# A change to a kernel

A Trainium2 kernel in raw Bass. Each change is traced through the code before it is run; then its result is given, and at the end why.

## The inputs

From the reference program:

~~~python
D_MODEL = 1024
BATCH = 1
SEQ = 256
DEPTH = 2
PLE_DIM = 256
R_HEADS = 4
R_DK = 64
R_DV = 128
R_CHUNK = 128
ROPE_BASE = 10000.0
M_HEADS = 4
M_DK = 64
M_DV = 128
M_CHUNK = 64
M_CONV = 4
AB_MIX = R_HEADS * R_DV + M_HEADS * M_DV
AB_SIZES = (R_HEADS * R_DK, R_HEADS * R_DK, R_HEADS * R_DV, R_HEADS * R_DV,
            M_HEADS * M_DK, M_HEADS * M_DK, M_HEADS * M_DV, M_HEADS * M_DV,
            M_HEADS, M_HEADS)
AB_COLS = sum(AB_SIZES)
N_HEADS = 16
N_KV_GROUPS = 2
HEAD_DIM = 64
CMP_BLOCK = 32
CMP_STRIDE = 16
CMP_HIDDEN = 256
SLC_BLOCK = 64
N_SELECT = 16
WINDOW = 512
Q_BLOCK = 128
NSA_SIZES = (N_HEADS * HEAD_DIM,) + (N_KV_GROUPS * HEAD_DIM,) * 6 + (N_HEADS * 3,)
NSA_COLS = sum(NSA_SIZES)
D_FF = 2816
FFN_CONV = 3
NEG = -1e30
BIG = 1e30
EPS = 1e-6
GRID_W = 64
CTX_LEN = 256
N_EVEN = (DEPTH + 1) // 2
N_ODD = DEPTH // 2
FOURIER_GROUPS = 4
FOURIER_GROUP_DIM = 128
FOURIER_WIDTH = FOURIER_GROUPS * FOURIER_GROUP_DIM
CONV_GROUPS = 4
CONV_WIDTH = 512
def setup_inputs(seed=0):
    out = dict(first_inputs(seed))
    for name, value in second_inputs(seed + 1).items():
        if name != "x":
            out[name + "_2"] = value
    return out
def setup_inputs(seed=0):
    import zlib
    import numpy as np
    out = dict(_drawn_inputs(seed))
    spreads = {}
    factors = {'ab_conv_b': 4.736,
     'ab_ret_norm_g': 5.344,
     'ab_ig_b': 8.0,
     'ab_m_norm_g': 5.768,
     'nsa_norm_g': 7.436,
     'nsa_q_norm_g': 8.0,
     'nsa_k_norm_g': 8.0,
     'nsa_cmp_pos_k': 8.0,
     'nsa_gate_b': 6.603,
     'ffn_norm_g': 2.882,
     'ffn_conv_b': 4.158,
     'ple_norm_g': 4.304,
     'ple_gate_norm_g': 8.0,
     'ctx_2': 13.323,
     'b_mod_2': 5.339,
     'norm_mix_g_2': 7.407,
     'norm_ffn_g_2': 36.559,
     'q_norm_g_2': 64.0,
     'k_norm_g_2': 64.0,
     'sink_logit_2': 8.0,
     'b_router_g_2': 57.612,
     'b_router_e_2': 64.0,
     'nsa_cmp_pos_v': 5.985,
     'c_ctx_2': 2.701}
    for name, (base, spread) in spreads.items():
        noise = np.random.default_rng([zlib.crc32(name.encode()), seed]).standard_normal(out[name].shape)
        drawn = base * np.exp(spread * noise) if base else spread * noise
        out[name] = __import__('jax').numpy.asarray(drawn.astype(out[name].dtype))
    for name, factor in factors.items():
        out[name] = (out[name] * factor).astype(out[name].dtype)
    return out
~~~

## The kernel

This version passes the check below. Parts that the changes do not touch are left out, as marked.

~~~python
from contextlib import ExitStack
import numpy as np
import concourse.bass as bass
from concourse import mybir
F32 = mybir.dt.float32
I32 = mybir.dt.int32
U32 = mybir.dt.uint32
ALU = mybir.AluOpType
ACT = mybir.ActivationFunctionType
AXX = mybir.AxisListType.X
P = 128
D = 1024
T = 256
KC = D // P
# ... lines 15 to 18 left out
NC_CMP = (T - 32) // 16 + 1
NE = 32
# ... lines 21 to 25 left out
def constant_table():
    entries = []
    def add(name, a):
        a = np.asarray(a, np.float64)
        full = np.zeros((P, a.shape[1]))
        full[:a.shape[0]] = a
        entries.append((name, full))
    i = np.arange(P)
    add("ident", np.eye(P))
    add("eps", np.full((P, 1), EPS))
    add("ones", np.ones((P, T)))
# ... lines 37 to 48 left out
    inv = 10000.0 ** (-np.arange(32) / 32.0)
    inv16 = 10000.0 ** (-np.arange(16) / 16.0)
    t = np.arange(T)
    ang = (t[:, None].astype(np.float32) * inv.astype(np.float32)[None, :]).astype(np.float64)
    ax = np.stack([(t // 64)[:, None] * inv16, (t % 64)[:, None] * inv16], 1).reshape(T, 32)
    for j in range(2):
        r = slice(j * P, (j + 1) * P)
# ... lines 56 to 59 left out
        valid = (16 * np.arange(NC_CMP) + 31)[None, :] <= t[r][:, None]
# ... lines 61 to 63 left out
        add(f"band{j}", np.concatenate([band, np.zeros((P, T))], 1))
        w = 2 * np.pi * np.outer(t[r], t) / T
        add(f"dft{j}", np.concatenate([np.cos(w[:, 0:P + 1]), np.sin(w[:, 1:P])], 1) / np.sqrt(T))
    w = 2 * np.pi * np.outer(i, i) / P
    add("dft_cos", np.cos(w) / np.sqrt(P))
    add("dft_nsin", -np.sin(w) / np.sqrt(P))
# ... lines 70 to 75 stand in the diff
    slot = (rank % 16) * 4 + 2 * ((rank >> 5 ^ rank >> 3) & 1) + ((rank >> 4 ^ rank >> 2) & 1)
    add("number_in_slot", np.broadcast_to(np.argsort(slot) + 1, (P, CAP)))
    add("token", i[:, None] + P * np.arange(4)[None, :] - NO_TOKEN)
    late = ("ident", "eps", "ones", "up_to", "iota", "number_in_slot", "token", "axcos0", "axsin0", "band0", "axcos1", "axsin1", "band1")
# ... lines 80 to 88 left out
    return np.concatenate([full for _, full in entries], 1).astype(np.float32), at
# ... lines 90 to 92 left out
def kp(v):
    return v.reshape(-1, P).T
# ... lines 95 to 98 left out
def param_table(x):
# ... lines 100 to 111 left out
    items += [(f"pos{n}", x[f"nsa_cmp_pos_{n}"][0].reshape(16, P).T) for n in "kv"]
# ... lines 113 to 128 left out
class Progress:
    def __init__(self, name, sem, eng, table):
        self.name, self.sem, self.eng, self.table, self.n = name, sem, eng, table, 0
    def step(self, instr, *keys):
        instr.then_inc(self.sem, 1)
        self.n += 1
        for k in keys:
            assert (self.name, k) not in self.table or self.table[self.name, k] == self.n, k
            self.table[self.name, k] = self.n
        return instr
    def settle(self):
        self.eng.wait_ge(self.sem, self.n)
def build_program(nc, a, out, table, PARAM_AT, stop=None):
    ctx = ExitStack()
    with ctx:
# ... lines 144 to 148 left out
        HTF = sb("normed_t", KC * 512)[:, :]
        HT = HTF.rearrange("p (k t) -> p k t", k=KC)
        XS = sb("scaled", 2 * D)[:, :].rearrange("p (t d) -> p t d", t=2)
        ring = sb("ring", RING * 4096)
        CST = sb("consts", CONST_AT["decay0"][0] + 7760)
        Z = sb("arena", 12288)
# ... lines 155 to 159 left out
        PS = ctx.enter_context(nc.psum_tensor("psum", [P, 8, 512], F32))
        slots = [ring[:, i * 4096:(i + 1) * 4096] for i in range(RING)]
        sems = {n: sem(f"{n}_done") for n in ("pe", "act", "dve", "pool")}
# ... lines 163 to 167 left out
        AB_DEAD = CONST_AT["decay0"][0]
        def cst(name, rows=P):
            o, n = CONST_AT[name]
            return CST[0:rows, o:o + n]
        ident = cst("ident")
        def upto(who, key):
            return table.get((who, key), 1)
        def wait(eng, who, key):
            eng.wait_ge(sems[who], upto(who, key))
        def prm(name, rows=P):
            o, n = PARAM_AT[name]
            return PRM[0:rows, o:o + n]
# ... lines 180 to 293 left out
        def freed(eng, tile):
            wait(eng, "dve" if tile.startswith("mod") else "pe", tile + ".used")
        def load_tile(sp, name, parts):
            if owner_of[name]:
                freed(sp, owner_of[name])
            for view, src in parts:
                sp.dma_start(view(W(name)), src).then_inc(ring_sem[slot_of[name]], 16)
        class Tensor:
# ... lines 302 to 305 left out
            def take(self, b, who, key):
                if b in self.banks:
                    wait(self.eng, *self.banks[b])
                self.banks[b] = (who, key)
# ... lines 310 to 313 left out
            def weights(self, name):
                self.eng.wait_ge(ring_sem[slot_of[name]], need[name])
                return W(name)
# ... lines 317 to 356 left out
        def norm_dve(dv, p, name, tiles, g, shift=None, scaled=()):
# ... lines 358 to 362 left out
        def norm_columns(dv, p, name, tiles, g, shift=None):
            for t in tiles:
                for hf in range(1 if (name, t) in SHARED else 2):
# ... lines 366 to 375 left out
                    src = PS[:, norm_bank(name, t, hf), :].rearrange("p (k t) -> p k t", k=4)
# ... lines 377 to 395 left out
        def rows(te, name, t, bank, reader, n=512, c0=0, src=None, tag=None, last=False, kc=KC, k0=0, within=(-1, None)):
# ... lines 397 to 401 left out
            src = HT if src is None else src
# ... lines 403 to 617 left out
        def ab_dve(dv, p):
# ... lines 619 to 711 left out
            src = lambda t, j: PS[:, ((3, 4), (6, 7))[j][t], 0:258].rearrange("p (h e) -> p h e", h=2)
# ... lines 713 to 762 left out
        def mod_sum(te, i, v):
            te.eng.wait_ge(sems["dve"], upto("dve", f"mod{i}.{2 * v + 1}.used"))
# ... lines 765 to 802 left out
        DOWN_BANK = {1: 6, 2: 7, 7: 4, 4: 5, 6: 1, 5: 2, 3: 0}
# ... lines 804 to 807 left out
        DOWN_T = [[XS0, XS1, two_of(Z[:, 11264:12288])],
# ... lines 809 to 819 left out
        DOWN_LEFT = {1: hidden_at(0, 0), 2: hidden_at(1, 0), 3: sum_at(3), 4: hidden_at(1, 1), 5: sum_at(0), 6: sum_at(1), 7: sum_at(2)}
        DOWN_RIGHT = {1: weight_at(0, 0), 2: weight_at(1, 0), 3: weight_at(1, 1), 4: total_at(2), 5: weight_at(0, 1), 6: total_at(0), 7: total_at(1)}
        def ffn_pe(te, i):
# ... lines 823 to 828 left out
            def product(which, pairs, key=None):
                b, left, right = DOWN_BANK[which], DOWN_LEFT[which], DOWN_RIGHT[which]
# ... lines 831 to 836 left out
            def down(d):
                te.weights(f"ffn{i}.down{d}")
                for j in (2 * d, 2 * d + 1):
# ... lines 840 to 846 left out
                    if first:
                        pe.wait_ge(sems["dve"], upto("dve", f"ffn{i}.s{d}"))
                        pe.wait_ge(sems["dve"], upto("dve", f"ffn{i}.t1.{d}"))
# ... lines 850 to 854 left out
                    if first:
                        pe.wait_ge(sems["dve"], upto("dve", f"ffn{i}.t4.{d}"))
# ... lines 857 to 864 left out
            def down_last():
# ... lines 866 to 871 left out
                for d in (4, 5):
                    pe.wait_ge(sems["dve"], upto("dve", f"ffn{i}.s{d}"))
                    pe.wait_ge(sems["dve"], upto("dve", f"ffn{i}.t4.{d}"))
# ... lines 875 to 929 left out
        def ffn_dve(dv, p, i):
# ... lines 931 to 943 left out
            def hidden_sums(d):
                n = 2 if d < 5 else 1
                a = lambda k, t: GT[:, 4 * d + k:4 * d + 2 * n:2, P * t:P * t + P]
                s1, s2, s3, s4 = [DOWN_S[d % 2][x][:, 0:n] for x in range(4)]
                if d >= 2:
                    dv.wait_ge(sems["pe"], upto("pe", f"ffn{i}.down{d - 2}.used"))
                p.settle()
                p.step(dv.tensor_tensor(s1, a(0, 1), a(1, 1), ALU.add))
                p.step(dv.tensor_tensor(s3, a(0, 0), a(0, 1), ALU.subtract))
                p.settle()
                p.step(dv.tensor_tensor(s2, s1, a(0, 0), ALU.subtract))
                p.settle()
                p.step(dv.tensor_tensor(s4, a(1, 0), s2, ALU.subtract), f"ffn{i}.s{d}")
            def weight_sums(d, halves=(0, 1)):
                name = f"ffn{i}.down{d}"
                dv.wait_ge(ring_sem[slot_of[name]], need[name])
                if d >= 2:
                    dv.wait_ge(sems["pe"], upto("pe", f"ffn{i}.down{d - 2}.used"))
                n = 2 if d < 5 else 1
                w = W(name)[:, 0:2 * n * D].rearrange("p (j c h a n) -> p j c h a n", j=n, c=2, h=2, a=2)
                w11, w12, w21, w22 = w[:, :, 0, 0], w[:, :, 0, 1], w[:, :, 1, 0], w[:, :, 1, 1]
                t2, t3, t4 = DOWN_T[d]
# ... lines 966 to 995 left out
            dv.wait_ge(sems["pe"], upto("pe", f"ffn{i}.up10.used"))
# ... lines 997 to 1009 left out
            def done(which):
                dv.wait_ge(sems["pe"], upto("pe", f"ffn{i}.p{which}"))
# ... lines 1012 to 1037 left out
        def emb_turn(te, i):
# ... lines 1039 to 1041 left out
            for t in range(2):
                for k in range(2):
                    m = pe.transpose(PS[:, (7, 0)[i], 256 * k + P * t:256 * k + P * t + P], ptok[:, t, P * k:P * k + P], ident)
            p.step(m, f"ple{i}.ptr")
        def emb_product(te, i, t):
            pe, p = te.eng, te.p
            pe.wait_ge(sems["act"], upto("act", f"ple{i}.pt"))
            w2 = te.weights(f"ple{i}.w")[:, 0:2048].rearrange("p (k n) -> p k n", k=2)
            for n in range(2):
                te.take(4 + 2 * t + n, "dve", f"ple{i}.e{t}")
                for k in range(2):
                    m = pe.matmul(PS[:, 4 + 2 * t + n, :], PT[:, k, P * t:P * t + P], w2[:, k, 512 * n:512 * n + 512],
                                  start=(k == 0), stop=(k == 1))
            p.step(m, f"ple{i}.e.t{t}", *([f"ple{i}.w.used"] if t == 1 else []))
# ... lines 1056 to 1090 left out
        def ple_dve(dv, p, i):
# ... lines 1092 to 1096 left out
            for t in range(2):
                for n in range(2):
# ... lines 1099 to 1104 left out
                    c = slice(512 * n, 512 * n + 512)
# ... lines 1106 to 1113 left out
        NQ = Z[:, 0:2048].rearrange("p (t n) -> p t n", t=2)
        NQT = Z[:, 2048:4096].rearrange("p (c t) -> p c t", c=8)
        NK = Z[:, 4096:5120].rearrange("p (t a g u e) -> p t a g u e", t=2, a=2, g=2, u=2)
        NB = [Z[:, o:o + 1024].rearrange("p (u n) -> p u n", u=2) for o in (0, 1024, 4096)]
        NV = Z[:, 5120:5632].rearrange("p (t a g e) -> p t a g e", t=2, a=2, g=2)
        NKT = Z[:, 5632:6656].rearrange("p (c t) -> p c t", c=4)
# ... lines 1120 to 1131 stand in the diff
        GTS = Z[:, 11574:11670].rearrange("p (t n) -> p t n", t=2)
        NMX = Z[:, 11670:11734]
        NSUM = Z[:, 11734:11798]
        NGS = Z[:, 11798:11862]
# ... lines 1136 to 1138 left out
        QA = {(t, h): HT[:, 4 * h:4 * h + 4, P * t:P * t + P] for t in range(2) for h in range(2)}
        QS = {i: block4(XS[:, (i - 1) // 2, 512 * ((i - 1) % 2):512 * ((i - 1) % 2) + 512]) for i in (1, 2, 3, 4)}
        QT = {2: block4(Z[:, 2048:4096]), 3: block4(Z[:, 4096:6144]), 4: block4(CST[:, AB_DEAD:AB_DEAD + 2048])}
        QU = Z[:, 9558:10070]
        QW = Z[:, 10070:10582]
        QBANK = {1: 0, 2: 0, 6: 1, 5: 2, 3: 3, 7: 1, 4: 2}
        QSUM = lambda n, t: NQ[:, t, 512 * n:512 * n + 512]
        def query_blocks():
            w0, w1 = [W(f"nsa.q{n}").rearrange("p (k n) -> p k n", k=8) for n in range(2)]
            return w0[:, 0:4], w1[:, 0:4], w0[:, 4:8], w1[:, 4:8]
# ... lines 1149 to 1156 stand in the diff
            def gates(t):
                w = te.weights("nsa.c")[:, 2304:2688].rearrange("p (k n) -> p k n", k=8)
                if t == 0:
                    te.take(4, "dve", "nsa.gb")
                pe.wait_ge(sems["dve"], upto("dve", f"n.nsa.ht{t}"))
                for k in range(KC):
# ... lines 1163 to 1183 stand in the diff
                te.take(b, "dve", f"nsa.qt{n}{t}")
                for c in range(4):
                    m = pe.transpose(PS[:, b, P * c:P * c + P], NQ[:, t, 512 * n + P * c:512 * n + P * c + P], ident)
                p.step(m, f"nsa.qtr{n}{t}")
            def key_turn(t):
                pe.wait_ge(sems["dve"], upto("dve", f"nsa.kn{t}"))
                te.take(4 + 2 * t, "dve", f"nsa.kt{t}")
                for c in range(4):
                    m = pe.transpose(PS[:, 4 + 2 * t, P * c:P * c + P], NK[:, t, c // 2, c % 2].rearrange("p u e -> p (u e)"), ident)
# ... lines 1193 to 1200 left out
            def weights_turn(t):
                pe.wait_ge(sems["dve"], upto("dve", f"nsa.cp{t}"))
                te.take(2 + t, "dve", f"nsa.pct{t}")
                for g in range(2):
                    m = pe.transpose(PS[0:120, 2 + t, P * g:P * g + P], SC[:, t, 8 * g:8 * g + 8, :].rearrange("p h n -> p (h n)"), ident)
# ... lines 1206 to 1210 left out
            te.weights("nsa.q0")
            te.take(0, "dve", "nsa.qn00")
            pe.wait_ge(sems["dve"], upto("dve", "n.nsa.ht0"))
            query(1, QA[0, 0], w11)
            norm_pe(te, "n.nsa", (1,))
            gates(0)
# ... lines 1217 to 1262 stand in the diff
            query_turn(0, 0)
            query_turn(1, 0)
            query_turn(1, 1)
            pe.wait_ge(sems["dve"], upto("dve", "nsa.vc"))
            te.take(7, "dve", "nsa.vb")
            for g in range(2):
                m = pe.matmul(PS[0:120, 7, 64 * g:64 * g + 64], cst("cmp_rep", NC_CMP), VC[:, g, :], start=True, stop=True)
# ... lines 1270 to 1276 left out
            for t in range(2):
                rows(te, "nsa.s", t, 4 + t, ("dve", f"nsa.kn{t}"), last=t == 1, within=(5 if t else -1, turns))
# ... lines 1279 to 1289 left out
            for w in range(n + 2):
# ... lines 1291 to 1302 left out
                if 1 <= w < n + 1:
                    v = w - 1
                    t, c = HEADS2[v]
                    for u in range(2):
                        pe.wait_ge(sems["act"], upto("act", f"nsa.e{v}{u}"))
                        te.take(4 + u, ("dve", "act")[u], f"nsa.pt{v}{u}")
                        for j in range(2 * (t + 1)):
                            m = pe.transpose(PS[:, 4 + u, P * j:P * j + P], NB[v % 3][:, u, P * j:P * j + P], ident)
                        p.step(m, f"nsa.ptr{v}{u}")
                if w >= 2:
# ... lines 1313 to 1315 left out
                    if v % 4 == 3:
                        pe.wait_ge(sems["dve"], upto("dve", f"nsa.gs{gi}"))
                        for a_ in range(2):
                            b = 2 * ((w + 1) % 2) + a_
                            te.take(b, "act", f"nsa.bc{gi}{a_}")
                            for j in range(4):
                                for u in range(2):
                                    q = 16 * gi + 8 * a_ + 2 * j + u
                                    m = pe.matmul(PS[64 * u:64 * u + 64, b, P * j:P * j + P], NGS[:, q:q + 1].to_broadcast([P, 64]), ident,
# ... lines 1325 to 1337 left out
            for t in range(2):
                pe.wait_ge(sems["dve"], upto("dve", f"nsa.y{2 * t + 1}"))
                for n in range(2):
                    rows(te, f"nsa.out{n}", t, 4 + 2 * t + n, ("dve", f"nsa.res{n}{t}"), src=YH, last=t == 1,
                         within={(1, 0): (0, lambda: emb_turn(te, 1)), (1, 1): (0, lambda: norm_pe(te, "n.ffn1", (0,)))}.get((t, n), (-1, None)))
        def nsa_act(ac, p, after):
            def squares(src, key, cols=512, rows_=P):
                p.settle()
                p.step(ac.activation(NSQ[0:rows_, 0, 0:cols], src[0:rows_, 0:cols], ACT.Square), key + ".sq")
# ... lines 1347 to 1349 left out
            def queries(n, t):
# ... lines 1351 to 1354 left out
                squares(QSUM(n, t) if n or t else PS[:, 0, :], f"nsa.q{n}{t}")
                root(f"nsa.q{n}{t}", 16 * (2 * n + t), 8)
            ac.wait_ge(sems["pe"], upto("pe", "nsa.p1"))
            p.step(ac.activation(QU, PS[:, 0, :], ACT.Copy), "nsa.v")
            queries(0, 0)
            ac.wait_ge(sems["dve"], upto("dve", "nsa.gb"))
            p.step(ac.activation(GTS, GTS, ACT.Sigmoid), "nsa.gates")
# ... lines 1362 to 1368 stand in the diff
            queries(1, 1)
            queries(0, 1)
            for t in range(2):
                ac.wait_ge(sems["dve"], upto("dve", f"nsa.sub{t}"))
# ... lines 1373 to 1378 left out
            for w in range(n + 2):
                for u in range(2):
# ... lines 1381 to 1388 left out
                    if u == 0 and 0 <= v < n:
# ... lines 1390 to 1393 left out
                        p.step(ac.activation(NPT[v % 2][:, 1, 0:2 * L], PS[:, 5, 0:2 * L], ACT.Copy), f"nsa.pt{v}1")
                if w >= 2 and (w - 2) % 4 == 3:
                    gi = (w - 2) // 4
                    if gi:
                        ac.wait_ge(sems["dve"], upto("dve", f"nsa.y{gi - 1}"))
                    for a_ in range(2):
                        ac.wait_ge(sems["pe"], upto("pe", f"nsa.bcp{gi}{a_}"))
# ... lines 1401 to 1406 stand in the diff
                s = NST[0:rows_, o:o + ng]
                p.step(dv.tensor_reduce(s, src.rearrange("p (h e) -> p h e", h=ng), AXX, ALU.add))
                p.settle()
# ... lines 1410 to 1413 left out
            def scale_query(n, t, s):
                dv.wait_ge(sems["act"], upto("act", f"nsa.q{n}{t}.rs"))
                p.step(dv.tensor_tensor(NQ[:, t, 512 * n:512 * n + 512].rearrange("p (h e) -> p h e", h=8),
                                        (QSUM(n, t) if n or t else PS[:, 0, :]).rearrange("p (h e) -> p h e", h=8),
                                        s.unsqueeze(2).to_broadcast([P, 8, 64]), ALU.mult), f"nsa.qn{n}{t}")
            def query_copy(n, t):
                dv.wait_ge(sems["pe"], upto("pe", f"nsa.qtr{n}{t}"))
                p.step(dv.tensor_scalar(NQT[:, 4 * n:4 * n + 4, P * t:P * t + P], PS[:, 2 * t + n, :].rearrange("p (c t) -> p c t", c=4),
                                        prm("nsa_qg"), 0.125, ALU.mult, ALU.mult), f"nsa.qt{n}{t}")
            def scale_keys(t, s):
                dv.wait_ge(sems["act"], upto("act", f"nsa.k{t}.rs"))
                s = s.rearrange("p (a j g) -> p a j g", a=2, j=2)
                src = PS[:, 4 + t, :].rearrange("p (a j g e) -> p a j g e", a=2, j=2, g=2)
                for a_ in range(2):
                    for u in range(2):
                        p.step(dv.tensor_tensor(NK[:, t, a_, :, u, :], src[:, a_, 0], s[:, a_, 0].unsqueeze(2).to_broadcast([P, 2, 64]),
                                                ALU.mult))
                p.step(dv.tensor_copy(NV[:, t], src[:, :, 1]), f"nsa.kn{t}")
            def key_copy(t):
                dv.wait_ge(sems["pe"], upto("pe", f"nsa.ktr{t}"))
                for a_ in range(2):
# ... lines 1435 to 1443 stand in the diff
                    p.step(dv.tensor_copy(YH[:, 4 * g:4 * g + 4, P * t:P * t + P], PS[:, 6 + g, :].rearrange("p (c t) -> p c t", c=4)),
                           f"nsa.oc{t}{g}")
            def summed(which, dst, part, key):
                dv.wait_ge(sems["pe"], upto("pe", f"nsa.p{which}"))
                p.settle()
                p.step(dv.tensor_tensor(dst, part, PS[:, QBANK[which], :], ALU.add), key)
            def query_norm(n, t):
                scale_query(n, t, mean(f"nsa.q{n}{t}", NSQ[:, 0, :], 8, 16 * (2 * n + t)))
            p.settle()
            p.step(dv.tensor_tensor(QS[1], QA[1, 0], QA[1, 1], ALU.add))
            p.step(dv.tensor_tensor(QS[3], QA[0, 0], QA[1, 0], ALU.subtract))
            p.settle()
            p.step(dv.tensor_tensor(QS[2], QS[1], QA[0, 0], ALU.subtract))
            p.settle()
            p.step(dv.tensor_tensor(QS[4], QA[0, 1], QS[2], ALU.subtract))
            for n in range(2):
                dv.wait_ge(ring_sem[slot_of[f"nsa.q{n}"]], need[f"nsa.q{n}"])
            w11, w12, w21, w22 = query_blocks()
            p.step(dv.tensor_tensor(QT[3], w22, w12, ALU.subtract))
# ... lines 1463 to 1465 left out
            p.step(dv.tensor_tensor(QT[2], w22, w12, ALU.subtract))
            p.settle()
            p.step(dv.tensor_tensor(QT[4], w21, QT[2], ALU.subtract), "nsa.t4")
            query_norm(0, 0)
# ... lines 1470 to 1502 stand in the diff
                p.step(dv.tensor_scalar(KCT[r, :, u, :], PS[r, 6, 0:30].rearrange("p (g n) -> p g n", g=2), prm("nsa_kg0")[r], None, ALU.mult),
                       *(["nsa.kct"] if u else []))
            query_copy(0, 0)
# ... lines 1506 to 1510 left out
            def block_bias(t):
                dv.wait_ge(sems["pe"], upto("pe", f"nsa.cs{t}"))
                p.step(dv.tensor_tensor(SC[:, t], PS[:, t, 0:240].rearrange("p (h n) -> p h n", h=16),
                                        cst(f"cmp_add{t}").unsqueeze(1).to_broadcast([P, 16, 15]), ALU.add), f"nsa.sc{t}")
            def block_maximum(t):
# ... lines 1516 to 1518 left out
                p.step(dv.tensor_tensor(SC[:, t], SC[:, t], st[t].unsqueeze(2).to_broadcast([P, 16, 15]), ALU.subtract), f"nsa.sub{t}")
# ... lines 1520 to 1523 left out
            for g in range(2):
                p.step(dv.tensor_tensor(VB[:, g], PS[0:120, 7, 64 * g:64 * g + 64].unsqueeze(1).to_broadcast([120, 8, 64]),
                                        cst("cmp_own", 120).unsqueeze(2).to_broadcast([120, 8, 64]), ALU.mult),
# ... lines 1527 to 1530 left out
            for t in range(2):
# ... lines 1532 to 1536 left out
                p.step(dv.tensor_tensor(SC[:, t], SC[:, t], cst(f"cmp_mul{t}").unsqueeze(1).to_broadcast([P, 16, 15]), ALU.mult))
                p.settle()
                p.step(dv.tensor_tensor(st[t].unsqueeze(2), st[t].unsqueeze(2), gt[:, :, 0:1], ALU.mult))
                p.settle()
                p.step(dv.tensor_tensor(SC[:, t], SC[:, t], st[t].unsqueeze(2).to_broadcast([P, 16, 15]), ALU.mult), f"nsa.cp{t}")
# ... lines 1542 to 1552 left out
            for w in range(n + 2):
                for u in range(2):
                    if w < n:
# ... lines 1556 to 1560 left out
                        for a_ in range(2):
                            o, q = L * a_, 16 * (w // 4) + 8 * a_ + 2 * (w % 4) + u
                            p.step(dv.tensor_tensor_reduce(NB[w % 3][:, u, o:o + L], PS[:, 2 * (w % 2) + u, o:o + L],
                                                           cst("causal_add")[:, P * (1 - t):256], -1.0, 3e38, ALU.add, ALU.min, NMX[:, q:q + 1]),
# ... lines 1565 to 1633 left out
        def em_pe(te):
# ... lines 1635 to 1641 left out
            def first_half(nm, *products):
                te.weights(f"em.{nm}")
                w11, w12, w21, w22 = em_blocks(nm)
# ... lines 1645 to 1653 left out
            def token_rest():
                w11, w12, w21, w22 = em_blocks("a")
# ... lines 1656 to 1664 left out
                pe.wait_ge(sems["dve"], upto("dve", "em.a.t4"))
                pe.wait_ge(sems["dve"], upto("dve", "em.a.22"))
                product("a", 4, EA22, ET4["a"], "p4", first=False)
            def columns(nm):
                w11, w12, w21, w22 = em_blocks(nm)
# ... lines 1670 to 1677 left out
                pe.wait_ge(sems["dve"], upto("dve", f"em.{nm}.t4"))
# ... lines 1679 to 1698 left out
            for n in range(9):
                if n < 8:
                    s_, g = n // 4, n % 4
# ... lines 1702 to 1715 left out
            w11, t1, w21, w22 = out_blocks()
# ... lines 1717 to 1776 left out
        def em_dve(dv, p):
# ... lines 1778 to 1786 left out
            def weight_sums(nm):
                name = f"em.{nm}"
                dv.wait_ge(ring_sem[slot_of[name]], need[name])
                w11, w12, w21, w22 = em_blocks(nm)
# ... lines 1791 to 1870 left out
            for n in range(8):
                s_, g = n // 4, n % 4
# ... lines 1873 to 1882 left out
            w11, w12, w21, w22 = out_blocks()
# ... lines 1884 to 1895 left out
            def summed(which, q, part, dst, key):
                dv.wait_ge(sems["pe"], upto("pe", f"em.o{which}{q}"))
                p.settle()
                p.step(dv.tensor_tensor(dst, part, PS[:, OUT_BANK.get(which, OUT_BANK[7])[q], :], ALU.add), key)
# ... lines 1900 to 1944 left out
        def at_pe(te):
            pe, p = te.eng, te.p
            for n, t in AT_QUERIES:
# ... lines 1948 to 1951 left out
                rows(te, f"at.q{n}", t, at_bank(n, t), ("dve", f"at.qn{n}{t}"), last=t == 1,
                     within=(0 if (n, t) == (1, 0) else -1, lambda: norm_pe(te, "n.mix1", (1,))))
# ... lines 1954 to 2015 left out
            for t in range(2):
                pe.wait_ge(sems["dve"], upto("dve", f"at.y{2 * t + 1}"))
                for n in range(2):
                    rows(te, f"at.out{n}", t, 4 + 2 * t + n, ("dve", f"at.res{n}{t}"), src=YH, last=t == 1,
                         within=(0 if n and t else -1, lambda: norm_pe(te, "n.moe1", (0,))))
        def at_act(ac, p):
# ... lines 2022 to 2030 left out
            for t in range(4):
                ac.wait_ge(sems["pe"], upto("pe", f"at.kv.t{t}"))
# ... lines 2033 to 2183 left out
        class Experts:
# ... lines 2185 to 2255 left out
            def weights(self, c, q, h, o, n):
                for part in self.slots[(6 * c + 2 * q + h) % self.ns]:
                    if o < part.shape[1]:
                        return part[:, o:o + n]
                    o -= part.shape[1]
# ... lines 2261 to 2268 left out
            def load_weights(self, sp, n):
# ... lines 2270 to 2282 left out
                elif home == "top" and self.nt == 4:
                    sp.wait_ge(sems["pe"], upto("pe", "em.out0.used"))
# ... lines 2285 to 2288 left out
                src = self.w[n % 6 // 2][2 * (n // 6) + n % 2].rearrange("(p k) n -> p (k n)", p=P)
                if n >= 6 * PAIRS - 2:
                    sp.dma_start(self.slots[i][0][:, 0:2048], src[:, 0:2048]).then_inc(self.w_loaded[i], 16)
                    return
                o = 0
                for part in self.slots[i]:
                    sp.dma_start(part, src[:, o:o + part.shape[1]]).then_inc(self.w_loaded[i], 16)
                    o += part.shape[1]
            def load_second_halves(self, sp):
                for n in (6 * PAIRS - 2, 6 * PAIRS - 1):
                    src = self.w[2][2 * (n // 6) + n % 2].rearrange("(p k) n -> p (k n)", p=P)
                    sp.dma_start(self.slots[n % self.ns][0][:, 2048:4096], src[:, 2048:4096]).then_inc(self.second_halves, 16)
            def load_router(self, sp):
                sp.wait_ge(sems["dve"], upto("dve", "moe0.end" if self.l else "ple1.res11"))
                sp.dma_start(ROUTER[:, :, 0:4], a["w_router_g_2"][self.l].rearrange("(p k) n -> p k n", k=KC)).then_inc(self.router_in, 16)
                sp.dma_start(ROUTER[:, :, 4:36], a["w_router_e_2"][self.l].rearrange("(p k) n -> p k n", k=KC)).then_inc(self.router_in, 16)
            def sp(self, sp, tiles):
# ... lines 2306 to 2314 left out
                with sp.If(n > 0):
                    sp.dma_start(self.OXM[:, 0:self.nt, :], xm_dram[0:P * self.nt, :].rearrange("(t p) d -> p t d", p=P)).then_inc(self.o_rows, 16)
                    with sp.Fori(0, n) as j:
                        sp.wait_ge(self.y, j + 1)
                        e = sp.value_load(OVF[0:1, bass.ds(j, 1)], min_val=0, max_val=NE - 1)
                        for k in range(3):
                            src = self.w[k][bass.ds(e, 1)].rearrange("a (p k) n -> p (a k n)", p=P)
                            sp.dma_start(self.o_slots[k], src).then_inc(self.o_loaded, 16)
# ... lines 2323 to 2416 left out
            def pe(self, te):
# ... lines 2418 to 2466 left out
                ones, blocks = cst("ones")[:, 0:P], PS[:, b, 0:32 * (nt + 1)].rearrange("p (t e) -> p t e", e=NE)
# ... lines 2468 to 2503 left out
                with pe.If(n > 0):
                    pe.wait_ge(self.o_rows, 16)
                    with pe.Fori(0, n) as j:
# ... lines 2507 to 2517 left out
                        m.then_inc(self.t1, 1)
# ... lines 2519 to 2530 left out
                        w2 = self.o_slots[2].rearrange("p (j n) -> p j n", j=4)
# ... lines 2532 to 2555 left out
            def act(self, ac, p, after):
# ... lines 2557 to 2577 left out
                for c in range(PAIRS):
# ... lines 2579 to 2585 left out
                    ac.wait_ge(sems["pe"], upto("pe", f"{L}.hidt.{c}"))
# ... lines 2587 to 2592 left out
                ac.activation(SM[0:1, 831:832], cst("ones", 1)[:, 0:1], ACT.Copy).then_inc(self.y, 1)
                with ac.If(n > 0):
                    with ac.Fori(0, n) as j:
                        ac.wait_ge(self.picked, j + 1)
                        ac.activation(OXA, PS[:, 0, :], ACT.Copy).then_inc(self.xa, 1)
                        ac.wait_ge(self.t1, j + 1)
                        ac.activation(OXT.rearrange("p (h j) r -> p j h r", h=2), PS[:, 1, :].rearrange("p (j h r) -> p j h r", j=4, h=2),
                                      ACT.Copy).then_inc(self.xt, 1)
# ... lines 2601 to 2603 left out
                        ac.activation(OYB, PS[:, 6, :], ACT.Copy).then_inc(self.block, 1)
                        ac.wait_ge(self.slots_turned, j + 1)
                        ac.activation(self.OSL[:, 0:P * self.nt], PS[:, 3, 0:P * self.nt], ACT.Copy).then_inc(self.slots_of, 1)
# ... lines 2607 to 2622 left out
            def dve(self, dv, p):
# ... lines 2624 to 2726 left out
                def add(c, i, *keys):
                    t, n = self.units[i]
                    dv.wait_ge(sems["pe"], upto("pe", f"{L}.sum{i}.{c}"))
                    xr = X[:, t, 512 * n:512 * n + 512]
                    p.step(dv.tensor_tensor(xr, xr, PS[:, self.unit_bank[i], :], ALU.add), f"{L}.add{i}.{c}", *keys)
# ... lines 2732 to 2759 left out
                with dv.If(n_over > 0):
                    with dv.Fori(0, n_over) as j:
                        dv.wait_ge(self.selected, 6 * j + 1)
                        dv.tensor_tensor(self.ohit, four(self.rb, CAP), row_of(cst("iota"), CAP), ALU.is_equal).then_inc(self.selected, 1)
# ... lines 2764 to 2807 left out
        def gate_rows(po, j, layer, v):
            for r in range(2 - layer):
                po.dma_start(GB[:, r, :], mod_dram[layer, r:r + 1, D * v:D * v + D].to_broadcast([P, D])).then_inc(gate_loaded[j], 16)
# ... lines 2811 to 2832 left out
        def _(po):
            p = Progress("pool", sems["pool"], po, table)
            po.wait_ge(ring_sem[slot_of["ab.mqk"]], need["ab.mqk"])
            for i in range(2):
                po.dma_start(GB[:, i, :], a["ple_norm_g"][i:i + 1, :].to_broadcast([P, D])).then_inc(emb_sem[i], 16)
            if on("mod"):
# ... lines 2839 to 2842 left out
                po.wait_ge(sems["pe"], upto("pe", "em.b.used"))
# ... lines 2844 to 2958 left out
~~~

## The check

Each version is built for the chip and then run in the instruction-level simulator with its race detector on. The run must end, and the outputs must be finite and agree with the reference within bounds. A version can fail by a data race, a semaphore race, a deadlock, NaN or inf, wrong values, a read of memory that it has not written, or a refusal by the build. The simulator fills memory that was never written with NaN and refuses most reads of bytes that still belong to an earlier tile.

## Change 1, to the kernel above

~~~diff
--- before.py
+++ after.py
@@ -70,6 +70,7 @@
     r = np.arange(8 * NC_CMP)
     add("cmp_rep", (np.arange(NC_CMP)[:, None] == r[None, :] % NC_CMP))
     add("cmp_own", (r[:, None] // NC_CMP == np.arange(8)[None, :]))
+    add("cmp_sum", (i[:, None] % 32 == np.arange(30)[None, :]) | (i[:, None] % 32 == 30))
     add("up_to", (i[:, None] <= i[None, :]))
     add("iota", np.broadcast_to(np.arange(P), (P, P)))
     rank = np.arange(CAP)
@@ -1120,12 +1121,12 @@
         NSQ = Z[:, 6656:7680].rearrange("p (b n) -> p b n", b=2)
         NPT = [Z[:, o:o + 1024].rearrange("p (u n) -> p u n", u=2) for o in (6656, 7680)]
         NBC = Z[:, 8704:9728].rearrange("p (a n) -> p a n", a=2)
-        BLK = Z[:, 7680:8640].rearrange("p (v l c) -> p v l c", v=2, l=16)
-        HID = Z[:, 8640:9152].rearrange("p (v n) -> p v n", v=2)
-        HIDT = Z[:, 9152:9272].rearrange("p (v c n) -> p v c n", v=2, c=2)
-        KCN = Z[0:30, 9272:9400]
+        BLK = Z[:, 7680:8704].rearrange("p (v l c) -> p v l c", v=2, l=16)
+        HPART = Z[:, 8704:9216].rearrange("p (v n) -> p v n", v=2)
+        HIDT = Z[:, 9216:9336].rearrange("p (v c n) -> p v c n", v=2, c=2)
+        KCN = Z[0:30, 9336:9464]
         KCT = SM[:, 256:316].rearrange("p (g u n) -> p g u n", g=2, u=2)
-        VC = Z[0:NC_CMP, 9430:9558].rearrange("p (g e) -> p g e", g=2)
+        VC = Z[0:NC_CMP, 12102:12230].rearrange("p (g e) -> p g e", g=2)
         VB = Z[0:120, 9558:10582].rearrange("p (g h e) -> p g h e", g=2, h=8)
         SC = Z[:, 10582:11062].rearrange("p (t h n) -> p t h n", t=2, h=16)
         PCT = Z[0:120, 11062:11574].rearrange("p (t g q) -> p t g q", t=2, g=2)
@@ -1149,8 +1150,10 @@
         def nsa_pe(te):
             pe, p = te.eng, te.p
             w11, t1, w21, w22 = query_blocks()
-            def query(which, left, right, *keys):
+            def query(which, left, right, *keys, within=(-1, None)):
                 for k in range(4):
+                    if k == within[0]:
+                        within[1]()
                     m = pe.matmul(PS[:, QBANK[which], :], left[:, k, :], right[:, k, :], start=which != 2 and k == 0, stop=k == 3,
                                   skip_group_check=which == 2)
                 p.step(m, f"nsa.p{which}", *keys)
@@ -1163,21 +1166,40 @@
                     m = pe.matmul(PS[:, 4, 64 * t:64 * t + 48], HT[:, k, P * t:P * t + P], w[:, k, :], start=(k == 0), stop=(k == KC - 1))
                 if t == 1:
                     p.step(m, "nsa.gt")
-            def hidden_turn(v):
-                pe.wait_ge(sems["act"], upto("act", f"nsa.hid{v}"))
-                te.take(7, "dve", f"nsa.hidt{v}")
-                for c in range(2):
-                    m = pe.transpose(PS[:, 7, 64 * v + 30 * c:64 * v + 30 * c + 30], HID[0:30, v, P * c:P * c + P], ident[0:30, 0:30])
-                p.step(m, f"nsa.hidtr{v}")
-            def hidden(v, step):
+            def projection(v):
+                w = te.weights("nsa.c")[:, 0:2048].rearrange("p (k n) -> p k n", k=8)
+                te.take(6 + v, "dve", f"nsa.blk{v}")
+                for k in range(KC):
+                    m = pe.matmul(PS[:, 6 + v, 0:T], w[:, k, P * v:P * v + P], HT[:, k, 0:T], start=(k == 0), stop=(k == KC - 1))
+                p.step(m, f"nsa.c{v}")
+            def hidden_sums():
+                te.take(7, "act", "nsa.hidt")
+                for v in range(2):
+                    pe.wait_ge(sems["act"], upto("act", f"nsa.part{v}"))
+                    for c in range(2):
+                        m = pe.matmul(PS[:, 7, 60 * v + 30 * c:60 * v + 30 * c + 30], HPART[:, v, P * c:P * c + P], cst("cmp_sum"), start=True, stop=True)
+                p.step(m, "nsa.hsum")
+            def hidden(v):
                 w = te.weights(f"nsa.w1{'kv'[v]}").rearrange("p (c n) -> p c n", c=16)
-                te.take(5 - v, "act", f"nsa.hid{v}")
+                te.take(5 - v, "act", f"nsa.part{v}")
                 pe.wait_ge(sems["dve"], upto("dve", f"nsa.blk{v}"))
                 for l in range(16):
-                    if l == 8:
-                        step()
-                    m = pe.matmul(PS[0:30, 5 - v, 0:256], BLK[:, v, l, :], w[:, l, :], start=(l == 0), stop=(l == 15))
+                    g = 32 * (l % 4)
+                    m = pe.matmul(PS[g:g + 32, 5 - v, 0:256], BLK[:, v, l, :], w[:, l, :], start=(l < 4), stop=(l >= 12))
                 p.step(m, f"nsa.hidden{v}", f"nsa.w1{'kv'[v]}.used")
+            def compressed():
+                w2 = te.weights("nsa.c")[:, 2048:2304].rearrange("p (v c n) -> p v c n", v=2, c=2)
+                pe.wait_ge(sems["act"], upto("act", "nsa.hidt"))
+                te.take(6, "dve", "nsa.kcn")
+                for c in range(2):
+                    m = pe.matmul(PS[0:30, 6, 0:64], HIDT[:, 0, c, :], w2[:, 0, c, :], start=(c == 0), stop=(c == 1))
+                p.step(m, "nsa.cmpk")
+                te.take(5, "dve", "nsa.vc")
+                for g in range(2):
+                    for c in range(2):
+                        m = pe.matmul(PS[0:15, 5, 64 * g:64 * g + 64], HIDT[:, 1, c, 15 * g:15 * g + 15], w2[:, 1, c, :],
+                                      start=(c == 0), stop=(c == 1))
+                p.step(m, "nsa.cmpv", "nsa.c.used")
             def query_turn(n, t):
                 b = 2 * t + n
                 pe.wait_ge(sems["dve"], upto("dve", f"nsa.qn{n}{t}"))
@@ -1217,46 +1239,23 @@
             pe.wait_ge(sems["act"], upto("act", "nsa.v"))
             query(2, QA[0, 1], w21)
             gates(1)
-            w = te.weights("nsa.c")[:, 0:2048].rearrange("p (k n) -> p k n", k=8)
-            for v in range(2):
-                te.take(6 + v, "dve", f"nsa.blk{v}")
-                for g in range(2):
-                    lo = P * v + 64 * g
-                    for k in range(KC):
-                        pe.matmul(PS[0:64, 6 + v, 256 * g:256 * g + 256], w[:, k, lo:lo + 64], HT[:, k, 0:T],
-                                  start=(k == 0), stop=(k == KC - 1))
-                        m = pe.matmul(PS[64:128, 6 + v, 256 * g:256 * g + 255], w[:, k, lo:lo + 64], HT[:, k, 1:T],
-                                      start=(k == 0), stop=(k == KC - 1))
-                p.step(m, f"nsa.c{v}")
-                if v == 0:
-                    te.weights("nsa.q1")
-                    pe.wait_ge(sems["dve"], upto("dve", "nsa.t4"))
-                    te.take(1, "dve", "nsa.u")
-                    query(6, QS[2], QT[2], "nsa.q0.used")
-                    te.take(2, "dve", "nsa.w")
-                    query(5, QS[1], t1)
-                    te.take(3, "dve", "nsa.qs10")
-                    query(3, QS[4], w22, "nsa.q1.used")
-            hidden(0, lambda: None)
-            hidden(1, lambda: hidden_turn(0))
-            w2 = te.weights("nsa.c")[:, 2048:2304].rearrange("p (v c n) -> p v c n", v=2, c=2)
-            pe.wait_ge(sems["dve"], upto("dve", "nsa.hidt0"))
-            te.take(6, "dve", "nsa.kcn")
-            for c in range(2):
-                m = pe.matmul(PS[0:30, 6, 0:64], HIDT[:, 0, c, :], w2[:, 0, c, :], start=(c == 0), stop=(c == 1))
-            p.step(m, "nsa.cmpk")
+            projection(0)
+            projection(1)
+            te.weights("nsa.q1")
+            pe.wait_ge(sems["dve"], upto("dve", "nsa.t4"))
+            te.take(1, "dve", "nsa.u")
+            query(6, QS[2], QT[2], "nsa.q0.used")
+            te.take(2, "dve", "nsa.w")
+            query(5, QS[1], t1)
+            te.take(3, "dve", "nsa.qs10")
+            query(3, QS[4], w22, "nsa.q1.used")
+            hidden(0)
+            hidden(1)
             te.take(1, "dve", "nsa.u7")
-            query(7, QS[3], QT[3])
-            hidden_turn(1)
+            query(7, QS[3], QT[3], within=(2, hidden_sums))
+            compressed()
             te.take(2, "dve", "nsa.qs01")
             query(4, QA[1, 1], QT[4])
-            pe.wait_ge(sems["dve"], upto("dve", "nsa.hidt1"))
-            te.take(7, "dve", "nsa.vc")
-            for g in range(2):
-                for c in range(2):
-                    m = pe.matmul(PS[0:15, 7, 64 + 64 * g:128 + 64 * g], HIDT[:, 1, c, 15 * g:15 * g + 15], w2[:, 1, c, :],
-                                  start=(c == 0), stop=(c == 1))
-            p.step(m, "nsa.cmpv", "nsa.c.used")
             pe.wait_ge(sems["dve"], upto("dve", "nsa.kcn"))
             te.take(6, "dve", "nsa.kct")
             p.step(pe.transpose(PS[:, 6, 0:30], KCN, ident[0:30, 0:30]), "nsa.kctr")
@@ -1362,7 +1361,9 @@
             queries(1, 0)
             for v in range(2):
                 ac.wait_ge(sems["pe"], upto("pe", f"nsa.hidden{v}"))
-                p.step(ac.activation(HID[0:30, v, :], PS[0:30, 5 - v, 0:256], ACT.Gelu_apprx_tanh), f"nsa.hid{v}")
+                p.step(ac.activation(HPART[:, v, :], PS[:, 5 - v, 0:256], ACT.Copy), f"nsa.part{v}")
+            ac.wait_ge(sems["pe"], upto("pe", "nsa.hsum"))
+            p.step(ac.activation(HIDT.rearrange("p v c n -> p (v c n)"), PS[:, 7, 0:120], ACT.Gelu_apprx_tanh), "nsa.hidt")
             ac.wait_ge(sems["pe"], upto("pe", "nsa.cmpk"))
             squares(PS[:, 6, :], "nsa.kc", 64, 30)
             root("nsa.kc", 96, 1, 30)
@@ -1401,6 +1402,9 @@
                         p.step(ac.activation(NBC[:, a_, :], PS[:, 2 * ((w + 1) % 2) + a_, :], ACT.Copy), f"nsa.bc{gi}{a_}")
         def nsa_dve(dv, p):
             p.step(dv.memset(KCT, 0.0))
+            p.step(dv.memset(BLK[:, :, :, 31:32], 0.0))
+            for v in range(2):
+                p.step(dv.tensor_copy(BLK[:, v, :, 30], prm(f"pos{'kv'[v]}")))
             norm_columns(dv, p, "n.nsa", (1,), lambda t: g_nsa)
             def mean(key, src, ng, o, rows_=P):
                 dv.wait_ge(sems["act"], upto("act", key + ".sq"))
@@ -1435,9 +1439,15 @@
                     p.step(dv.tensor_scalar(NKT[:, 2 * a_:2 * a_ + 2, P * t:P * t + P],
                                             PS[:, 4 + 2 * t, 256 * a_:256 * a_ + 256].rearrange("p (c t) -> p c t", c=2),
                                             prm(f"nsa_kg{1 + a_}"), None, ALU.mult), *([f"nsa.kt{t}"] if a_ else []))
-            def hidden_copy(v):
-                dv.wait_ge(sems["pe"], upto("pe", f"nsa.hidtr{v}"))
-                p.step(dv.tensor_copy(HIDT[:, v], PS[:, 7, 64 * v:64 * v + 60].rearrange("p (c n) -> p c n", c=2)), f"nsa.hidt{v}")
+            def blocks(v):
+                dv.wait_ge(sems["pe"], upto("pe", f"nsa.c{v}"))
+                for g in range(2):
+                    src = PS[64 * g:64 * g + 64, 6 + v, 0:T].rearrange("p (n b s) -> p n b s", b=8, s=2)
+                    for s_ in range(2):
+                        r = slice(64 * s_, 64 * s_ + 64)
+                        for j in range(2):
+                            p.step(dv.tensor_copy(BLK[r, v, 8 * j:8 * j + 8, 15 * g:15 * g + 15].rearrange("p b n -> p n b"),
+                                                  src[:, j:j + NC_CMP, :, s_]), *([f"nsa.blk{v}"] if (g, s_, j) == (1, 1, 1) else []))
             def compressed_copy(t):
                 for g in range(2):
                     dv.wait_ge(sems["pe"], upto("pe", f"nsa.cpv{t}{g}"))
@@ -1470,33 +1480,23 @@
             dv.wait_ge(sems["pe"], upto("pe", "nsa.gt"))
             p.step(dv.tensor_tensor(GTS, PS[:, 4, 0:128].rearrange("p (t n) -> p t n", t=2)[:, :, 0:48],
                                     prm("gate_b").unsqueeze(1).to_broadcast([P, 2, 48]), ALU.add), "nsa.gb")
-            for v in range(2):
-                dv.wait_ge(sems["pe"], upto("pe", f"nsa.c{v}"))
-                src = PS[:, 6 + v, :].rearrange("p (g n b c) -> p g n b c", g=2, n=16, b=8)
-                for j in range(2):
-                    pos = prm(f"pos{'kv'[v]}")[:, 8 * j:8 * j + 8].unsqueeze(1).to_broadcast([P, NC_CMP, 8])
-                    for g in range(2):
-                        p.step(dv.tensor_tensor(BLK[:, v, 8 * j:8 * j + 8, 15 * g:15 * g + 15].rearrange("p b n -> p n b"),
-                                                src[:, g, j:j + NC_CMP, :, 0], pos, ALU.add),
-                               *([f"nsa.blk{v}"] if (j, g) == (1, 1) else []))
-                if v == 0:
-                    dv.wait_ge(sems["act"], upto("act", "nsa.v"))
-                    summed(6, QU, QU, "nsa.u")
-                    summed(5, QW, QU, "nsa.w")
-                    summed(3, QSUM(1, 0), QW, "nsa.qs10")
-                    query_norm(1, 0)
-            hidden_copy(0)
+            blocks(0)
+            blocks(1)
+            dv.wait_ge(sems["act"], upto("act", "nsa.v"))
+            summed(6, QU, QU, "nsa.u")
+            summed(5, QW, QU, "nsa.w")
+            summed(3, QSUM(1, 0), QW, "nsa.qs10")
+            query_norm(1, 0)
+            summed(7, QSUM(1, 1), QW, "nsa.qs11")
+            summed(7, QU, QU, "nsa.u7")
             s = mean("nsa.kc", NSQ[0:30, 0, 0:64], 1, 96, 30)
             dv.wait_ge(sems["act"], upto("act", "nsa.kc.rs"))
             p.step(dv.tensor_scalar(KCN[:, 0:64], PS[0:30, 6, 0:64], s, None, ALU.mult))
             p.step(dv.tensor_scalar(KCN[:, 64:128], PS[0:30, 6, 0:64], s, None, ALU.mult), "nsa.kcn")
-            summed(7, QSUM(1, 1), QW, "nsa.qs11")
-            summed(7, QU, QU, "nsa.u7")
-            hidden_copy(1)
+            dv.wait_ge(sems["pe"], upto("pe", "nsa.cmpv"))
+            p.step(dv.tensor_copy(VC, PS[0:15, 5, 0:128].rearrange("p (g e) -> p g e", g=2)), "nsa.vc")
             query_norm(1, 1)
             summed(4, QSUM(0, 1), QU, "nsa.qs01")
-            dv.wait_ge(sems["pe"], upto("pe", "nsa.cmpv"))
-            p.step(dv.tensor_copy(VC, PS[0:15, 7, 64:192].rearrange("p (g e) -> p g e", g=2)), "nsa.vc")
             dv.wait_ge(sems["pe"], upto("pe", "nsa.kctr"))
             for u in range(2):
                 r = slice(64 * u, 64 * u + 64)
~~~

### Trace

1. Hunks in order.
 - `cmp_sum`: new 30-column constant.
 - Arena: `BLK` 7680:8704 (32 columns per l), `HPART` 8704:9216, `HIDT` 9216:9336, `KCN` 9336:9464, `VC` 12102:12230.
 - `query`: gains `within`.
 - PE helpers: `projection` (banks 6, 7), `hidden_sums` (bank 7), `hidden` (banks 5, 4, four quadrants), `compressed` (banks 6, 5).
 - PE order: projections together, then queries 6, 5, 3, hidden sums inside query 7.
 - ACT: copies `HPART`, then one Gelu into `HIDT`.
 - DVE start: memset of column 31, position copies into column 30.
 - DVE: `blocks` replaces `hidden_copy` and the position add; sums and norms reordered; `VC` read from bank 5.

2. Sizes. `BLK` is 2*16*32 = 1024, `HPART` 2*256 = 512, `HIDT` 2*2*30 = 120, `KCN` 128, and `VC` 128. The slices match and touch without overlap. `NSQ` ends at 7680 and `QU` starts at 9558. `VC` ends at 12230, within 12288. The printed names nearest below end at `NGS` 11862; the three lines after it are left out, so a name between 11862 and 12288 cannot be excluded. `NPT[1]` (7680:8704) and `NBC` (8704:9728) overlap the scratch but are written in the head loop, after PE and DVE have passed `nsa.kctr` and `nsa.vc`.

3. Is the block layout the same? Before, lower partitions took token t, upper took t+1, and the index `..., 0` of c kept even t. For j=1, n=2, b=3, that is tokens 16*3+6 = 54 below and 55 above. `blocks` splits 0:256 as n=16, b=8, s=2; `src[:, j:j+15, :, s_]` at the same place gives 48+6+s = 54 or 55, put in partitions 64*s_. Column 15g+n and row l = 8j+b agree. Last trip j=1, n=14 uses slice index 15, token 240+14+1 = 255, in bounds. Both views are [64, 15, 8]. With g=0, s=1, the copy reads partitions 0:64 and writes 64:128. There is one input, so no two-input quadrant problem; the Trainium skill's VectorE page models an output starting in a different quadrant as at most a held instruction.

4. Projection output row m is channel 64g+e for `w[:, k, P*v:P*v+P]`, since the old lo was 128v+64g. So partitions 64g:64g+64 hold group g, as `blocks` reads. `gates(1)` has waited for `n.nsa.ht1` before either projection reads all 256 tokens.

5. Does the quadrant accumulation keep its bits? For l=0,1,2,3 the outputs are 0:32, 32:64, 64:96, 96:128 with start. Then l=4..15 return to the same quadrants without it, and l=12..15 stop. The Trainium skill's PSUM page says the clear covers the bank in the quadrants written, so the start of l=1 leaves quadrant 0 alone. Each `BLK[:, v, l, :]` is exactly 32 columns, so M=32 and no partition is left unwritten. Starts at 0, 32, 64 and 96 are the listed column tile positions, and different column tiles may share a bank. K is 128 throughout, so no different row tiles meet. This holds.

6. Value. Partial row 32q+n is the block sum over l%4==q; row 32q+30 is the position share; row 32q+31 is zero. Column n of `cmp_sum` picks rows with i%32 equal to n or 30. The four quadrants give the block sum plus position over all 16 l. n stops at 29, so row 30 is not doubled. `param_table` builds pos as [128, 16], matching `BLK[:, v, :, 30]`. The removed add used pos at 8j+b, the same l.

7. Who writes every byte that `hidden` reads? Columns 0:30 come from `blocks`, 30 from the copies, and 31 from the memset. The wait on `nsa.blk{v}` is a later count of the same DVE semaphore, so it covers the early writes. `HPART` is copied from all 128 rows, each written by `hidden`. Its out column 60v+30c+n equals the flattened `(v c n)` order of `HIDT`. The transposed orientation is right: stationary `HPART[:, v, 128c:...]` makes partitions the hidden units. Gelu still acts on the complete sum.

8. Could the early DVE writes hit an earlier reader of 7680:8704? The old first write came after `nsa.c0`; now it precedes `norm_columns` for tile 1. Preceding work is FFN 0 and PLE 0, whose products DVE collects through `done` and residual waits before reaching here. Scratch that ACT may use in the tile-1 norm stands in left-out lines, so this stays a small open risk.

9. Banks. Bank 4: `hidden(1)` waits for `nsa.gb`, DVE's read. Bank 7: `hidden_sums` waits for `nsa.blk1`; the later `vb` take waits for ACT's `nsa.hidt`. Bank 6: `compressed` waits for `nsa.blk0`; the `kct` take waits for `nsa.kcn`, which follows ACT's `kc.sq` through `mean`. Bank 5: `nsa.vc` take waits for `nsa.part0`, and `rows` for tile 1 then waits for `nsa.vc`. Bank 1: query 7 waits for `nsa.u`; the sums interrupt it after k=0,1 but write bank 7, so its partial survives. The repeated starts in bank 7 and those for g=0,1 in bank 5 clear bits only after the earlier columns are complete, so no accumulation is broken.

10. Is there a cycle? PE runs projections, then query 6 after `nsa.t4`, query 5, and query 3. Query 3 needs only its bank. DVE does `blocks`, u, w, `qs10`, norm(1,0). ACT's `queries(1, 0)` meets those, then copies part0 and part1 once hidden finishes; hidden needs `blk` and `gb`. PE sums, finishes query 7; ACT makes `hidt`; DVE passes `p7`. PE does cmpk and cmpv; ACT squares kc; DVE's mean, kcn and vc follow. ACT's `queries(1, 1)` needs `qs11`, already done. Query 4 reuses bank 2 after `nsa.w`. DVE then does norm(1,1) and sum 4 while PE reaches kctr after kcn. No one waits on a later act of its own waiter.

11. Same-engine hazards. `summed` settles before each add. The `QU`, `QW` order u, w, qs10, qs11, u7, qs01 keeps both `QW` reads before `VB` overwrites it, and `QU` keeps its order. `compressed` takes `nsa.c` for the last time and signals `nsa.c.used` after both projection and w2 reads, so the ring tile is not released early.

12. Is `cmp_sum` alive at its read? `QT[4]` overwrites CST from `decay0` on. Placement lines are left out; `cmp_rep` is likewise absent from `late` and is read later still. That suggests placement before `decay0`, without proving it. Growth is 120 bytes per partition.

13. Weighing: the riskiest new access is the four-quadrant accumulation, closed by per-quadrant clearing and M=32 with starts on l<4. What remains rests on left-out lines: the early `BLK` write, `VC` at 12102, and the constant's place. The printed lines show no fault, so the forecast is that the version passes.

Verdict before the run: it passes the check (chance of passing: 82 in 100).

### Result

The version passed the check. It also gave the right result on a Trainium2 chip.

## Why change 1 passed

A near version failed with a data race:

~~~text
PsumBankConflict: PSUM bank conflict (core 0): Activation READ(psum) and the earlier PE WRITE(psum) both use PSUM bank 7, partitions 0-31, and nothing orders them: the earlier instruction is PE instruction #876 and engine Activation is only synchronized with PE instructions through #874.
Prior Instruction I-7045 :  PE Matmult out=[dt.float32@psum_set+3678:[[4096, 128], [1, 30]]] in=[dt.float32@consts_set+5633:[[9621, 128], [1, 30]], dt.float32@arena_set+9088:[[12288, 128], [1, 128]]] start_tensor_calc=True stop_tensor_calc=True tile_size=(128, 128) tile_position=(0, 0)  update:S[pe_done]++1
[cut]
~~~

From that version to this one (the hunks that bear on the fault; one other is left out):

~~~diff
--- before.py
+++ after.py
@@ -1174,11 +1174,10 @@
                 p.step(m, f"nsa.c{v}")
             def hidden_sums():
+                te.take(7, "act", "nsa.hidt")
                 for v in range(2):
                     pe.wait_ge(sems["act"], upto("act", f"nsa.part{v}"))
-                    if v == 0:
-                        te.take(7, "act", "nsa.hidt1")
                     for c in range(2):
-                        m = pe.matmul(PS[:, 7, 64 * v + 30 * c:64 * v + 30 * c + 30], HPART[:, v, P * c:P * c + P], cst("cmp_sum"), start=True, stop=True)
-                    p.step(m, f"nsa.hsum{v}")
+                        m = pe.matmul(PS[:, 7, 60 * v + 30 * c:60 * v + 30 * c + 30], HPART[:, v, P * c:P * c + P], cst("cmp_sum"), start=True, stop=True)
+                p.step(m, "nsa.hsum")
             def hidden(v):
                 w = te.weights(f"nsa.w1{'kv'[v]}").rearrange("p (c n) -> p c n", c=16)
@@ -1365,8 +1363,6 @@
                 ac.wait_ge(sems["pe"], upto("pe", f"nsa.hidden{v}"))
                 p.step(ac.activation(HPART[:, v, :], PS[:, 5 - v, 0:256], ACT.Copy), f"nsa.part{v}")
-            for v in range(2):
-                ac.wait_ge(sems["pe"], upto("pe", f"nsa.hsum{v}"))
-                p.step(ac.activation(HIDT[:, v], PS[:, 7, 64 * v:64 * v + 60].rearrange("p (c n) -> p c n", c=2), ACT.Gelu_apprx_tanh),
-                       f"nsa.hidt{v}")
+            ac.wait_ge(sems["pe"], upto("pe", "nsa.hsum"))
+            p.step(ac.activation(HIDT.rearrange("p v c n -> p (v c n)"), PS[:, 7, 0:120], ACT.Gelu_apprx_tanh), "nsa.hidt")
             ac.wait_ge(sems["pe"], upto("pe", "nsa.cmpk"))
             squares(PS[:, 6, :], "nsa.kc", 64, 30)
~~~

The delicate place is PSUM bank 7. `hidden_sums` writes it with four matmuls, two for each v, and ScalarE then reads it through Gelu. In this version the step stands after both loops, `p.step(m, "nsa.hsum")`. ScalarE passes `ac.wait_ge(sems["pe"], upto("pe", "nsa.hsum"))` before its single read of `PS[:, 7, 0:120]`. Every write is therefore complete first. `te.take(7, "act", "nsa.hidt")` orders the writes after the earlier readers of the bank and makes the later `nsa.vb` take wait for the Gelu.

The near version stepped `nsa.hsum{v}` inside the loop, and ScalarE read v=0 after `hsum0`. The named PE write is at psum+3678 = 7*512 + 94, and 94 = 64 + 30, so v=1, c=1. Its arena+9088 is 8704 + 256 + 128, the same `HPART` slice. ScalarE was synchronized only through #874, likely the last v=0 matmul, while #876 was the v=1 write. The ScalarE side is thus likely the v=0 Gelu.

Its columns 0:60 are disjoint from 94:124, but the message counts bank and partitions. The Trainium skill's PSUM page gives the same rule: two engines may not touch one bank and quadrant at once, whatever the columns.

The split accumulation in `hidden` holds because `start=(l < 4)` gives each 32-partition quadrant its own clear.

The trace in hindsight. The forecast was right, but the trace closed the deciding risk only in part. Step 9 checked the takes around bank 7 and never asked whether ScalarE's read waits for all four matmuls; step 7 checked their columns and orientation. Step 5 soundly closed the quadrant accumulation.

Step 12 is false: "That suggests placement before `decay0`". The near version's message gives a row of 9621, so `decay0` starts at 9621 - 7760 = 1861, and `cmp_sum` is read at 5633, after it. `QT[4]` covers only 1861:3909, which is why it does not reach the constant there. Its "Growth is 120 bytes per partition" does not hold for the SBUF tile either: `CST` is `CONST_AT["decay0"][0] + 7760` columns in both versions, and an entry placed after `decay0` does not move that offset.

Steps 2, 8 and 12 rested on left-out lines. The pass settles in the simulator, and the right result on the chip supports, the `VC` placement, the early `BLK` writes and the constant's place.

To carry over. When several matmuls fill one PSUM bank for a reader on another engine, check that the reader waits for the last write to that bank and quadrant, or that each later write waits for the reader, even when it reads only columns already finished.
